# A change to a kernel

A Trainium2 kernel in Tile. Each change is traced through the code before it is run; then its result is given, and at the end why.

## The inputs

From the reference program:

~~~python
D_MODEL = 1024
BATCH = 1
SEQ = 2048
DEPTH = 1
CHUNK = 64
EPS = 1e-6
GDN_HEADS = 4
GDN_DK = 128
GDN_DV = 128
GDN_CONV = 4
GDN_QK = GDN_HEADS * GDN_DK
GDN_W = GDN_HEADS * GDN_DV
MLSTM_HEADS = 4
MLSTM_DH = 64
MLSTM_CONV = 4
MLSTM_W = MLSTM_HEADS * MLSTM_DH
S5_GROUPS = 16
S5_GROUP_CH = 16
S5_STATE = 64
S5_W = S5_GROUPS * S5_GROUP_CH
D_MIX = GDN_W + MLSTM_W + S5_W
D_FF = 2816
FFN_CONV = 3
IN_SPLITS = (GDN_QK, GDN_QK, GDN_W, GDN_W, GDN_HEADS, GDN_HEADS,
             MLSTM_W, MLSTM_W, MLSTM_W, MLSTM_W, MLSTM_HEADS, MLSTM_HEADS,
             S5_W)
D_IN = sum(IN_SPLITS)
kernel_name = 'hybrid_gdn_mlstm_s5_parallel_heads'
_first_inputs = setup_inputs
_narrow_inputs = setup_inputs
~~~

The reference program's inputs, by name, type and shape:

~~~text
x: float32 [1, 2048, 1024]
norm1_w: float32 [1, 1024]
w_in: float32 [1, 1024, 3344]
gdn_conv_w: float32 [1, 4, 1536]
gdn_a_log: float32 [1, 4]
gdn_dt_bias: float32 [1, 4]
gdn_norm_w: float32 [1, 128]
mlstm_conv_w: float32 [1, 4, 512]
mlstm_i_bias: float32 [1, 4]
mlstm_f_bias: float32 [1, 4]
mlstm_norm_w: float32 [1, 64]
s5_lam_re: float32 [1, 16, 64]
s5_lam_im: float32 [1, 16, 64]
s5_log_step: float32 [1, 16, 64]
s5_b_re: float32 [1, 16, 64, 16]
s5_b_im: float32 [1, 16, 64, 16]
s5_c_re: float32 [1, 16, 16, 64]
s5_c_im: float32 [1, 16, 16, 64]
s5_d: float32 [1, 256]
s5_w_glu: float32 [1, 256, 256]
w_out: float32 [1, 1024, 1024]
norm2_w: float32 [1, 1024]
w_up: float32 [1, 1024, 5632]
ffn_conv_w: float32 [1, 3, 5632]
ffn_conv_b: float32 [1, 5632]
w_down: float32 [1, 2816, 1024]
final_norm_w: float32 [1024]
~~~

## The kernel

This version passes the check below. Parts that the changes do not touch are left out, as marked.

~~~python
from contextlib import ExitStack
import concourse.bass as bass
import concourse.tile as tile
from concourse import mybir
from concourse._compat import with_exitstack
F32 = mybir.dt.float32
F32R = mybir.dt.float32r
I32 = mybir.dt.int32
AF = mybir.ActivationFunctionType
ALU = mybir.AluOpType
AX = mybir.AxisListType
SB = bass.MemoryType.SB
PSUM = bass.MemoryType.PSUM
DRAM = bass.MemoryType.DRAM
P = 128
L = 2048
DM = 1024
KD = DM // P
BT = 512
NB = L // BT
NCB = BT // P
H = 4
DFF = 2816
MF = DFF // P
HALF = 1024
# ... lines 26 to 32 left out
NRAW, NPART = 4, 8
# ... lines 34 to 37 left out
class Clock:
# ... lines 39 to 43 left out
        self.wr, self.rd, self.table, self.slots = {}, {}, None, {}
# ... lines 45 to 76 left out
        lo = ap.offset % ap.ap[0][0]
# ... lines 78 to 82 left out
        for k, (end, by) in log.get(name, {}).items():
# ... lines 84 to 121 left out
    def last(self, name):
        return max([0.0] + [v[0] for log in (self.wr, self.rd) for v in log.get(name, {}).values()])
    def tile(self, key, bufs, t):
        q = self.slots.setdefault(key, [])
        if len(q) >= bufs:
            self.rd[t.tensor.name] = {self.ALL: (self.last(q[-bufs]), None)}
        q.append(t.tensor.name)
    def slot(self, tag, bufs):
        q = self.slots.get(tag, [])
        return self.last(q[-bufs]) + self.SEM if len(q) >= bufs else 0.0
# ... lines 132 to 135 left out
        self.clock, self.key, self.eng = clock, key, eng
# ... lines 137 to 142 left out
class Pool:
    def __init__(self, clock, pool, name):
        self.clock, self.pool, self.name = clock, pool, name
    def tile(self, shape, dtype, **kw):
        t = self.pool.tile(shape, dtype, **kw)
        if "tag" in kw:
            self.clock.tile(kw["tag"], kw.get("bufs", 1), t)
        return t
# ... lines 151 to 153 left out
class Hybrid:
# ... lines 155 to 158 left out
        self.clock = Clock()
        self.V, self.A, self.G, self.T, self.S = (
            Engine(self.clock, k, e) for k, e in zip("VAGTS", (tc.nc.vector, tc.nc.scalar, tc.nc.gpsimd,
                                                               tc.nc.tensor, tc.nc.sync)))
# ... lines 163 to 173 left out
        V = self.V
        V.tensor_scalar(out=y.bitcast(I32), in0=x.bitcast(I32), scalar1=1, scalar2=None,
                        op0=ALU.logical_shift_right)
        V.tensor_scalar(out=y.bitcast(I32), in0=y.bitcast(I32), scalar1=-1, scalar2=0x5F3759DF,
                        op0=ALU.mult, op1=ALU.add)
        for _ in range(3):
# ... lines 180 to 183 left out
        V = self.V
        V.tensor_scalar(out=y, in0=x, scalar1=-88.0, scalar2=88.0, op0=ALU.max, op1=ALU.min)
        V.tensor_scalar(out=n, in0=y, scalar1=1.4426950408889634, scalar2=MAGIC, op0=ALU.mult, op1=ALU.add)
        V.tensor_scalar(out=n, in0=n, scalar1=MAGIC, scalar2=None, op0=ALU.subtract)
        V.scalar_tensor_tensor(out=r, in0=n, scalar=-0.693359375, in1=y, op0=ALU.mult, op1=ALU.add)
        V.scalar_tensor_tensor(out=r, in0=n, scalar=2.12194440e-4, in1=r, op0=ALU.mult, op1=ALU.add)
        V.tensor_scalar(out=q, in0=r, scalar1=1.0 / 5040, scalar2=None, op0=ALU.mult)
        for c in (1.0 / 720, 1.0 / 120, 1.0 / 24, 1.0 / 6, 0.5, 1.0):
            V.scalar_tensor_tensor(out=q, in0=q, scalar=c, in1=r, op0=ALU.add, op1=ALU.mult)
        V.tensor_scalar(out=i, in0=n, scalar1=127.0, scalar2=8388608.0, op0=ALU.add, op1=ALU.mult)
        V.scalar_tensor_tensor(out=y, in0=q, scalar=1.0, in1=i.bitcast(F32), op0=ALU.add, op1=ALU.mult)
    def setup(self):
        nc, ins, V, A, S = self.nc, self.ins, self.V, self.A, self.S
# ... lines 197 to 199 left out
        self.ps = self.pool("ps", space=PSUM, ctx=self.pctx)
        self.ident = cp.tile([P, P], F32, name="ident")
        S.dma_start(out=self.ident, in_=self.cst_d[C_ID])
    def params(self):
        nc, ins, V, A, S, cp = self.nc, self.ins, self.V, self.A, self.S, self.const
        rows = cp.tile([P, P], F32, name="rows", tag="rows", bufs=1)
        V.memset(rows, 0.0)
        S.dma_start(out=rows[0:8, :], in_=ins["norm1_w"].rearrange("o (k p) -> (o k) p", p=P))
        S.dma_start(out=rows[8:16, :], in_=ins["norm2_w"].rearrange("o (k p) -> (o k) p", p=P))
        S.dma_start(out=rows[16:64, :], in_=ins["gdn_conv_w"].rearrange("o t (i p) -> (o t i) p", p=P))
        S.dma_start(out=rows[64:80, :], in_=ins["mlstm_conv_w"].rearrange("o t (i p) -> (o t i) p", p=P))
        S.dma_start(out=rows[80:81, :], in_=ins["gdn_norm_w"])
        for e in range(2):
            S.dma_start(out=rows[81:82, e * 64:(e + 1) * 64], in_=ins["mlstm_norm_w"])
        S.dma_start(out=rows[82:84, :], in_=ins["s5_d"].rearrange("o (k p) -> (o k) p", p=P))
        for _ in range(2):
            self.w_load()
        cst = self.tp.tile([P, C_N - 1, P], F32, name="cst")
        S.dma_start(out=cst, in_=self.cst_d[1:].rearrange("c p f -> p c f"))
# ... lines 219 to 222 left out
        tp = self.ps.tile([P, 512], F32, tag="sd", bufs=3, name="tp")
        self.T.transpose(out=tp[:, 0:P], in_=rows, identity=self.ident)
        A.activation(out=par, in_=tp[:, 0:P], func=AF.Copy)
# ... lines 226 to 238 left out
        S.dma_start(out=self.gb[:, 4:8], in_=ins["gdn_dt_bias"].to_broadcast([P, 4]))
        S.dma_start(out=self.gb[:, 8:12], in_=ins["mlstm_i_bias"].to_broadcast([P, 4]))
        S.dma_start(out=self.gb[:, 12:16], in_=ins["mlstm_f_bias"].to_broadcast([P, 4]))
        self.al = cp.tile([P, 4], F32, name="al")
        S.dma_start(out=self.al, in_=ins["gdn_a_log"].to_broadcast([P, 4]))
# ... lines 244 to 248 left out
        self.mid_d = self.dram.tile([MF, P, L], F32, name="mid_d")
# ... lines 250 to 260 left out
        T, A, S, ins = self.T, self.A, self.S, self.ins
# ... lines 262 to 268 left out
            ps = self.ps.tile([P, 512], F32, tag="sd", bufs=3, name="psr")
            T.transpose(out=ps[:, 0:P], in_=r, identity=self.ident)
            A.activation(out=self.fpar[:, j, :], in_=ps[:, 0:44], func=AF.Copy)
    def split(self, hi, lo, w):
        self.A.activation(out=hi, in_=w, func=AF.Copy)
        self.G.tensor_tensor(out=lo, in0=w, in1=f32(hi), op=ALU.subtract)
    def mm(self, out, part, start, stop):
        lh, ll, rh, rl = part
        self.T.matmul(out=out, lhsT=lh, rhs=rh, start=start, stop=False)
        self.T.matmul(out=out, lhsT=lh, rhs=rl, start=False, stop=False)
        self.T.matmul(out=out, lhsT=ll, rhs=rh, start=False, stop=stop)
# ... lines 280 to 292 left out
        for tt in range(NCB):
# ... lines 294 to 302 left out
        self.Sst = [self.gp.tile([P, P], F32, tag=f"S{h}", bufs=2, name="S") for h in range(H)]
# ... lines 304 to 332 left out
    def w_split(self):
        while self.w_raw:
            yield self.w_raw[0], lambda: len(self.w_rdy) + self.w_two < 2, "wh", "wl"
            w = self.w_raw.pop(0)
            hi = self.wp.tile([P, KD, P], F32R, tag="wh", bufs=3, name="wh")
            lo = self.wp.tile([P, KD, P], F32R, tag="wl", bufs=3, name="wl")
# ... lines 339 to 343 left out
        self.S.dma_start(out=xt, in_=self.ins["x"][0, i * P:(i + 1) * P, :])
# ... lines 345 to 349 left out
        V = self.V
        V.tensor_tensor(out=t, in0=ss[:, :, 0], in1=ss[:, :, 1], op=ALU.add)
        V.tensor_scalar(out=t, in0=t, scalar1=1.0 / DM, scalar2=EPS, op0=ALU.mult, op1=ALU.add)
        self.rsqrt(out, t, ss[:, :, 0])
    def x_first(self):
        ss = self.xp.tile([P, NCB, 2], F32, tag="ss", bufs=2, name="ss")
        rs = self.xp.tile([P, 2, NCB], F32, tag="rs", bufs=2, name="rs")
        for t in range(NCB):
            junk = self.xp.tile([P, 512], F32, tag="junk", bufs=1, name="junk")
# ... lines 359 to 368 left out
    def x_prep(self, b):
        for tt in range(NCB):
            self.x_load(b * NCB + tt)
            yield 5.0 if b > 1 else 0.0
        ss = self.xp.tile([P, NCB, 2], F32, tag="ss", bufs=2, name="ss")
        rs = self.xp.tile([P, 2, NCB], F32, tag="rs", bufs=2, name="rs")
        for tt in range(NCB):
            junk = self.xp.tile([P, 512], F32, tag="junk", bufs=1, name="junk")
# ... lines 377 to 379 left out
        for tt in range(NCB):
# ... lines 381 to 385 left out
        ps = self.ps.tile([P, 4, P], F32, tag=psum[0], bufs=psum[1], name="psx")
# ... lines 387 to 389 left out
        self.A.activation(out=hi, in_=flat, func=AF.Copy, scale=wcol)
        self.V.scalar_tensor_tensor(out=lo, in0=flat, scalar=wcol, in1=f32(hi), op0=ALU.mult, op1=ALU.subtract)
    def norm1(self, n, ps, w):
        hi, lo = self.h_tiles()
# ... lines 394 to 407 left out
                [self.hp.tile([P, BT], F32R, tag=f"hl{k}", name="hl") for k in range(KD)])
    def norm_next(self, b, n):
        hi, lo = [], []
# ... lines 411 to 414 left out
        for k in range(KD):
            yield tags[k], lambda: self.kdone > k
            hi.append(self.hp.tile([P, BT], F32R, tag=f"hh{k}", name="hh"))
            lo.append(self.hp.tile([P, BT], F32R, tag=f"hl{k}", name="hl"))
# ... lines 419 to 422 left out
    def proj_next(self, ps, wh, wl):
        hi, lo = self.hT = self.hN
# ... lines 425 to 432 left out
        for j, (kind, i) in enumerate(ops):
# ... lines 434 to 443 left out
        for kind, i, ps, g in pr:
# ... lines 445 to 447 left out
    def proj(self, ps, wh, wl):
        hi, lo = self.hT
# ... lines 450 to 457 left out
        V = self.V
# ... lines 459 to 463 left out
        V.tensor_tensor(out=self.hcon, in0=self.halo, in1=tap(0, 3), op=ALU.mult)
# ... lines 465 to 467 left out
    def conv4(self, b, ps, ci, taps, out):
        V, A = self.V, self.A
# ... lines 470 to 473 left out
        acc = self.cv.tile([P, BT], F32, tag="acc", bufs=3, name="acc")
        A.activation(out=acc, in_=ps, func=AF.Copy, scale=taps[3])
# ... lines 476 to 487 left out
    def follow(self, b, kind, i, ps, st):
        A = self.A
        yield ps
        if kind in "qkv":
# ... lines 492 to 494 left out
            st["tiles"][i].append(t)
# ... lines 496 to 503 left out
        if kind in "gu":
            yield "acc"
            t = self.cv.tile([P, BT], F32, tag="acc", bufs=3, name="gu")
# ... lines 507 to 525 left out
        elif kind == "u":
# ... lines 527 to 530 left out
            if b == NB - 1 and i == 1:
                self.xctx.close()
                self.add_side(self.s5_part([(self.s5_run, (128, 128, 4)), (self.s5_glu, ())]))
    @staticmethod
    def ops_a(b):
        qkv = [[(n, h, 512 * j + h * P) for j, n in enumerate("qkv")] for h in range(H)]
        z = [[("z", h, 1536 + h * P)] for h in range(H)]
        m = [(n, j, 2056 + 256 * i + j * P) for i, n in enumerate(("mq", "mk", "mv", "mo")) for j in range(2)]
# ... lines 539 to 543 left out
    def main_a(self):
        self.posts = self.posted = self.drained = self.hblock = n = 0
        for b in range(NB):
            st = {"tiles": [[] for _ in range(H)], "z": [[] for _ in range(H)]}
            def take(kind, i, n):
                if kind == "q":
                    yield lambda: len(self.gdn_live) < 4
                if kind in "qz":
                    yield lambda: self.y_done > b * H + i - (Q_BUFS if kind == "q" else Z_BUFS)
                if kind == "mq" and i == 0:
                    yield lambda: not self.ml_busy
                    self.ml_busy = True
                    for nm in ("mk", "mv", "mo"):
                        st[nm] = self.mp.tile([P, 2, BT], F32, tag=nm, name=nm)
                yield lambda: self.w_rdy
                w = self.w_rdy.pop(0)
                if n == 0:
                    yield lambda: self.xdone >= b
                    yield tuple(self.xq)
                if b and kind == "g":
                    yield lambda: len(self.hN[1]) > 4
                tag = f"b{n % 3}"
                yield w[1], tag, lambda: self.drained >= n - 2
                return w, self.ps.tile([P, BT], F32, tag=tag, bufs=1, name="ps" + kind)
            def follow(kind, i, ps):
                self.add_side(self.post(self.follow(b, kind, i, ps, st)))
                if kind == "v":
                    self.gdn_live.append(Side(self.gdn(b, i, st["tiles"][i], st["z"][i], st)))
            ops = [op[:2] for op in self.ops_a(b)]
            last = ops[-2:] if b < NB - 1 else []
            for kind, i in ops[:len(ops) - len(last)]:
                w, ps = yield from take(kind, i, n)
                if kind == "g":
                    yield from self.norm1(n, ps, w) if b == 0 else self.proj_next(ps, *w)
                else:
                    yield from self.proj(ps, *w)
                n += 1
                follow(kind, i, ps)
            if last:
                yield from self.last_two(b, n, last, take, follow)
# ... lines 584 to 588 left out
        self.V.tensor_scalar(out=self.na, in0=self.na, scalar1=-1.0, scalar2=None, op0=ALU.mult)
    def gates(self, b, gs, gt):
        V, A, S, T = self.V, self.A, self.S, self.T
        gp = self.tp
        yield gs, "sd"
        pt = self.ps.tile([P, NCB, P], F32, tag="sd", bufs=3, name="pt")
# ... lines 595 to 598 left out
        tl = lambda nm, dt=F32, bufs=1, s=shp: gp.tile(s, dt, tag="G" + nm, bufs=bufs, name="G" + nm)
        y, ay, e, n, r, q, ii = tl("y"), tl("ay"), tl("e"), tl("n"), tl("r"), tl("q"), tl("ii", I32)
        bc = lambda a: a.unsqueeze(1).to_broadcast(shp)
        V.tensor_tensor(out=y, in0=pt[:, :, 0:16], in1=bc(self.gb), op=ALU.add)
# ... lines 603 to 645 left out
        V.tensor_tensor(out=acol.rearrange("p (c h) -> p c h", h=H), in0=y[:, :, 8:12],
                        in1=bcum.rearrange("p (c h) -> p c h", h=H), op=ALU.subtract)
# ... lines 648 to 668 left out
    def gdn(self, b, h, tiles, gz, gt):
# ... lines 670 to 677 left out
        big = lambda nm, bufs=2: gp.tile(sh, F32, tag="g_" + nm, bufs=bufs, name="g_" + nm)
        sm = lambda nm, n=NCB: gp.tile([P, n], F32, tag="s_" + nm, bufs=3, name="s_" + nm)
        side = lambda nm: self.ps.tile(sh, F32, tag="sd", bufs=3, name="sd_" + nm)
        hside = lambda nm: side(nm).rearrange("p c t -> p (c t)")[:, 0:256].rearrange("p (c t) -> p c t", c=NCB)
# ... lines 682 to 684 left out
        E = big("E")
# ... lines 686 to 692 left out
        D, DT = big("D"), big("DT", 3)
        for c in range(NCB):
            V.scalar_tensor_tensor(out=D[:, c, :], in0=E[:, c, :], scalar=gc[:, c:c + 1],
                                   in1=self.cst[C_CAPD], op0=ALU.subtract, op1=ALU.min, reverse0=True)
        e3 = sm("e3")
        V.tensor_tensor(out=e3, in0=E[:, :, P - 1], in1=gc, op=ALU.subtract)
        egc = sm("egc")
        ssq = sm("ssq", 2 * NCB)
        mkj = lambda: gp.tile([P, P], F32, tag="junk", bufs=1, name="junk")
        A.activation(out=e3, in_=e3, func=AF.Exp)
        A.activation(out=egc, in_=gc, func=AF.Exp)
        A.activation(out=D, in_=D, func=AF.Exp)
        junk = mkj()
        for c in range(NCB):
            A.activation(out=junk, in_=pk[:, c, :], func=AF.Square, accum_out=ssq[:, c:c + 1])
        kdec = big("kdec", 3)
# ... lines 709 to 713 left out
        for c in range(NCB):
            V.scalar_tensor_tensor(out=DT[:, c, :], in0=E[:, c, :], scalar=gc[:, c:c + 1],
                                   in1=self.cst[C_CAPT], op0=ALU.subtract, op1=ALU.min)
        junk = mkj()
        for c in range(NCB):
            A.activation(out=junk, in_=pq[:, c, :], func=AF.Square, accum_out=ssq[:, NCB + c:NCB + c + 1])
# ... lines 720 to 732 left out
        M = D
        for c in range(NCB):
            V.scalar_tensor_tensor(out=M[:, c, :], in0=gk[:, c, :], scalar=b2[:, c:c + 1], in1=D[:, c, :],
                                   op0=ALU.mult, op1=ALU.mult)
        Ti = big("T")
# ... lines 738 to 755 left out
        V.tensor_tensor(out=Ti, in0=mask(C_ID), in1=Ti, op=ALU.subtract)
# ... lines 757 to 759 left out
        Vi = big("V", 3)
# ... lines 761 to 765 left out
        for lev in range(1, NM):
# ... lines 767 to 775 left out
            W = gp.tile([P, NCB, 64], F32, tag="g_W", bufs=2, name="g_W")
            V.tensor_tensor(out=W, in0=pw, in1=self.upm[lev].unsqueeze(1).to_broadcast([P, NCB, 64]),
# ... lines 778 to 780 left out
            yield W, Ti, "sd"
            p1 = hside("p1")
            for c in range(NCB):
                T.matmul(out=p1[:, c, :], lhsT=Ti[:, c, :], rhs=W[:, c, :], start=True, stop=True)
            V.tensor_tensor(out=half(Vi, 1), in0=half(Vi, 1), in1=flat(p1), op=ALU.subtract)
# ... lines 786 to 794 left out
        W = gp.tile([P, NCB, 64], F32, tag="g_W", bufs=2, name="g_W")
        V.tensor_copy(out=W, in_=pw)
        yield W, Ti, "sd"
        p1 = side("p1")
        for c in range(NCB):
            T.matmul(out=p1[0:64, c, 0:64], lhsT=Ti[:, c, 0:64], rhs=W[:, c, :], start=True, stop=True)
# ... lines 801 to 822 left out
        self.Sst[h] = states.pop()
# ... lines 824 to 832 left out
        junk = mkj()
        for c in range(NCB):
            A.activation(out=junk, in_=po[:, c, :], func=AF.Square, accum_out=so[:, c:c + 1])
# ... lines 836 to 852 left out
    def mlstm(self, b, kT, vT, og, gt):
        V, A, G, T, S = self.V, self.A, self.G, self.T, self.S
        mp = self.mp
        tl = lambda nm, s, bufs=1: mp.tile(s, F32, tag="m_" + nm, bufs=bufs, name="m_" + nm)
# ... lines 857 to 864 left out
        for c in range(NCB):
            cc = slice(c * P, (c + 1) * P)
            hc = slice(c * H, (c + 1) * H)
# ... lines 868 to 880 left out
            V.tensor_tensor(out=ex[:, 0, :], in0=ac, in1=Ml, op=ALU.subtract)
            V.tensor_tensor(out=ex[:, 1, :], in0=mst, in1=Ml, op=ALU.subtract)
            mc = tl("mc", [P, H])
            V.tensor_tensor(out=mc, in0=gt["cmc"][:, hc], in1=mst, op=ALU.max)
            V.tensor_tensor(out=ex[:, 2, :], in0=mst, in1=mc, op=ALU.subtract)
            V.scalar_tensor_tensor(out=ex[:, 3, :], in0=mc, scalar=-1.0, in1=gt["bcum"][:, hc],
                                   op0=ALU.mult, op1=ALU.subtract)
# ... lines 888 to 893 left out
            for h in range(H):
                V.scalar_tensor_tensor(out=Dm[:, h, :], in0=Mr[:, h, :], scalar=ac[:, h:h + 1],
                                       in1=self.cst[C_CAPT], op0=ALU.subtract, op1=ALU.min, reverse0=True)
# ... lines 897 to 927 left out
            for h in range(H):
                j, e = divmod(h, 2)
                sl = slice(64 * e, 64 * e + 64)
                V.scalar_tensor_tensor(out=self.Cst[sl, j, :], in0=self.Cst[sl, j, :], scalar=ex[sl, 1, h:h + 1],
                                       in1=pu3[sl, j, 65 * e:65 * e + 65], op0=ALU.mult, op1=ALU.add)
            dn = tl("dn", [P, H])
            V.scalar_tensor_tensor(out=dn, in0=t1[:, :, 64], scalar=-1.0, in1=t1[:, :, 64],
                                   op0=ALU.mult, op1=ALU.max)
            V.tensor_tensor(out=dn, in0=dn, in1=ex[:, 3, :], op=ALU.max)
            V.reciprocal(out=dn, in_=dn)
            Hc = vT[:, :, cc].rearrange("p j (e d) -> p j e d", e=2)
            dn4 = dn.rearrange("p (j e) -> p j e", e=2).unsqueeze(3).to_broadcast([P, 2, 2, 64])
# ... lines 940 to 965 left out
    def s5_setup(self, pool):
        V, A, G, T, S, ins = self.V, self.A, self.G, self.T, self.S, self.ins
        NG = 16
        tl = lambda nm, s, dt=F32: pool.tile(s, dt, tag="t_" + nm, name="t_" + nm)
        tt = lambda o, a, b, op: V.tensor_tensor(out=o, in0=a, in1=b, op=op)
        ts = lambda o, a, c1, op0, c2=None, op1=None: (
            V.tensor_scalar(out=o, in0=a, scalar1=c1, scalar2=None, op0=op0) if op1 is None else
            V.tensor_scalar(out=o, in0=a, scalar1=c1, scalar2=c2, op0=op0, op1=op1))
        stt = lambda o, a, c, b, op0, op1: V.scalar_tensor_tensor(out=o, in0=a, scalar=c, in1=b, op0=op0, op1=op1)
        M, AD, SB = ALU.mult, ALU.add, ALU.subtract
        rows = tl("rows", [P, P])
        V.memset(rows, 0.0)
        for i, nm in enumerate(("s5_lam_re", "s5_lam_im", "s5_log_step")):
            for e in range(2):
                S.dma_start(out=rows[16 * i:16 * i + 16, 64 * e:64 * e + 64], in_=ins[nm][0])
        ctk = lambda nm: pool.tile([P, 4, P], F32, tag="t_ctk", bufs=2, name=nm)
        ct = ctk("t_ct")
        for i in range(2):
            for j, (a, b) in enumerate((("s5_c_re", "s5_c_im"), ("s5_c_im", "s5_c_re"))):
# ... lines 985 to 1095 left out
        NQ = 4
        for q0 in range(0, NG, NQ):
            sl = slice(q0, q0 + NQ)
            bq = lambda x: x[:, sl].unsqueeze(2).to_broadcast([P, NQ, 16])
            qt = lambda nm, n: pool.tile([P, NQ, n, 16], F32, tag="t_" + nm, bufs=2, name="t_" + nm)
            CA, IT = qt("CA", 9), qt("IT", 8)
            yield {"V": LEAD, "G": LEAD}
            for k in range(9):
                todo = [(V, CA[:, :, k, :], C1, C2, x1)]
                if k < 8:
                    todo.append((G, IT[:, :, 7 - k, :], BB1, BB2, x2))
                for e, o, p1, p2, xx in todo:
# ... lines 1108 to 1112 left out
            for g0 in range(0, NQ, 4):
# ... lines 1114 to 1116 left out
                for g in range(g0, g0 + 4):
                    T.transpose(out=pi[:, g - g0, :], in_=IT[:, g].rearrange("p t h -> p (t h)"), identity=self.ident)
                for g in range(g0, g0 + 4):
                    T.matmul(out=pk[0:16, g - g0, :], lhsT=BB1[:, q0 + g, :],
                             rhs=CA[:, g, 0:8, :].rearrange("p m j -> p (m j)"), start=True, stop=True)
                A.activation(out=IT[:, g0:g0 + 4].rearrange("p g t h -> p g (t h)"), in_=pi, func=AF.Copy)
# ... lines 1123 to 1125 left out
                for t in range(8):
                    S.dma_start(out=self.toep_d[16 * t:16 * t + 16, q0 + g0:q0 + g0 + 4, 16 * t:P],
# ... lines 1128 to 1133 left out
        c0, s0 = cs, si
        for k in range(3):
            tt(a, c0, c0, M)
            tt(b_, s0, s0, M)
            tt(z, c0, s0, M)
            tt(self.c8, a, b_, SB)
            ts(self.s8, z, 2.0, M)
            c0, s0 = self.c8, self.s8
# ... lines 1142 to 1144 left out
        for i in range(2):
# ... lines 1146 to 1151 left out
            while k <= 16:
# ... lines 1153 to 1169 left out
    def s5_first(self):
        self.xctx.close()
        c = ExitStack()
        yield from self.s5_setup(self.pool("s5s", side="right", ctx=c))
        c.close()
        self.x_pool()
        yield from self.x_prep(1)
    def s5_run(self, ep, n0, N, QG):
        V, A, G, T, S = self.V, self.A, self.G, self.T, self.S
        M, AD, SB = ALU.mult, ALU.add, ALU.subtract
        more = n0 + N < L // 8
        W = N + 1 if more else N
        NI = -(-W // 16)
        tl = lambda nm, b=1, w=N: ep.tile([P, QG, w], F32, tag="e_" + nm, bufs=b, name="e_" + nm)
        chunks = lambda d, g: d[16 * g:16 * g + 16, :, n0:n0 + N].rearrange("h t n -> t h n")
        def table(nm, b, w, d, g0):
            t = tl(nm, b, w)
            S.dma_start(out=t, in_=d[:, g0:g0 + QG, :])
            return t
        def load(g0):
            U = tl("U", 2)
            for g in range(QG):
                S.dma_start(out=U[:, g, :], in_=chunks(self.u_d, g0 + g))
            return U, table("inj", 2, P, self.inj_d, g0), table("rot", 1, 64, self.rot_d, g0)
        yield 1.0
        nxt = load(0)
        for g0 in range(0, 16, QG):
            U, inj, rot = nxt
            toep, ca = table("toep", 1, P, self.toep_d, g0), table("ca", 1, P, self.ca_d, g0)
            yield rot, "e_X"
            Cr, Sr, x1, x2, Z, X = [tl(nm, 1, NI * 16) for nm in ("Cr", "Sr", "x1", "x2", "Z", "X")]
            i0 = n0 // 16
            sq = [P, NI, 16]
            for g in range(QG):
                v = lambda t: t[:, g, :].rearrange("p (i j) -> p i j", j=16)
                hi = [rot[:, g, 32 + 16 * e + i0:32 + 16 * e + i0 + NI].unsqueeze(2).to_broadcast(sq)
                      for e in range(2)]
                lo = [rot[:, g, 16 * e:16 + 16 * e].unsqueeze(1).to_broadcast(sq) for e in range(2)]
                for e, o, a1, a2, t1, t2, op in ((V, Cr, 0, 1, x1, x2, SB), (G, Sr, 1, 0, Z, X, AD)):
                    e.tensor_tensor(out=v(t1), in0=hi[0], in1=lo[a1], op=M)
                    e.tensor_tensor(out=v(t2), in0=hi[1], in1=lo[a2], op=M)
                    e.tensor_tensor(out=v(o), in0=v(t1), in1=v(t2), op=op)
            yield Cr, Sr, U, inj, "sd"
            if g0 + QG < 16:
                nxt = load(g0 + QG)
            pi = self.ps.tile([P, QG, N], F32, tag="sd", bufs=3, name="pi")
            for g in range(QG):
                T.matmul(out=pi[:, g, :], lhsT=inj[:, g, :], rhs=U[:, g, :], start=True, stop=True)
# ... lines 1218 to 1220 left out
            V.tensor_copy(out=Z[:, :, 0], in_=self.s5c[:, g0:g0 + QG])
            V.tensor_tensor(out=Z[:, :, 1:W], in0=pi[:, :, 0:W - 1], in1=Cr[:, :, 1:W], op=M)
            yield sw
            V.tensor_tensor(out=x1[:, :, 1:W], in0=sw[:, :, 0:W - 1], in1=Sr[:, :, 1:W], op=M)
            V.tensor_tensor(out=Z[:, :, 1:W], in0=Z[:, :, 1:W], in1=x1[:, :, 1:W], op=AD)
            for g in range(QG):
                V.tensor_tensor_scan(out=X[:, g, 0:W], data0=self.r8[:, g0 + g:g0 + g + 1].to_broadcast([P, W]),
                                     data1=Z[:, g, 0:W], initial=0.0, op0=M, op1=AD)
            if more:
                V.tensor_copy(out=self.s5c[:, g0:g0 + QG], in_=X[:, :, N])
# ... lines 1231 to 1240 left out
            for g in range(QG):
                T.matmul(out=py[:, g, :], lhsT=toep[:, g, :], rhs=U[:, g, :], start=True, stop=False)
# ... lines 1243 to 1245 left out
            for g in range(QG):
                S.dma_start(out=chunks(self.ys_d, g0 + g), in_=X[:, g, 0:N])
    def s5_glu(self, ep):
        V, A, T, S = self.V, self.A, self.T, self.S
        NH = 128
# ... lines 1251 to 1253 left out
        for nh in range(2):
            ns = slice(nh * NH, (nh + 1) * NH)
            us, gs = [], []
            for hf in range(2):
                u = ep.tile([P, 8, NH], F32, tag="e_u", bufs=2, name="e_u")
                y = ep.tile([P, 8, NH], F32, tag="e_y", bufs=2, name="e_y")
                S.dma_start(out=u, in_=self.u_d[P * hf:P * hf + P, :, ns])
                S.dma_start(out=y, in_=self.ys_d[P * hf:P * hf + P, :, ns])
# ... lines 1262 to 1264 left out
            for hf in range(2):
                V.scalar_tensor_tensor(out=gs[hf], in0=us[hf], scalar=self.s5d[hf], in1=gs[hf],
                                       op0=ALU.mult, op1=ALU.add)
                A.activation(out=gs[hf], in_=gs[hf], func=AF.Gelu)
# ... lines 1269 to 1284 left out
    def s5_part(self, parts):
        yield lambda: not self.s5_busy
        self.s5_busy = True
        for part, args in parts:
            c = ExitStack()
            yield from part(self.pool("s5e", ctx=c), *args)
            c.close()
        self.s5_busy = False
    def w_out_load(self, wo, st):
# ... lines 1294 to 1300 left out
        for k in range(KD):
            yield raw[0]
            w = raw.pop(0)
            wh = wo.tile([P, DM], F32R, name=f"woh{k}")
            wl = wo.tile([P, DM], F32R, name=f"wol{k}")
            self.A.activation(out=wh, in_=w, func=AF.Copy)
            (self.V if k % 2 else self.G).tensor_tensor(out=wl, in0=w, in1=f32(wh), op=ALU.subtract)
            self.wout.append((wh, wl))
            if k + 2 < KD:
                load(k + 2)
    def out_prod(self, xs, y):
        yh, yl = y
        for c in range(2):
            tag = "big"
# ... lines 1315 to 1319 left out
            cc = slice(c * 512, (c + 1) * 512)
            for k in range(KD):
                yield lambda: len(self.wout) > k
                wh, wl = self.wout[k]
                yield wl
                self.mm(ps, (yh[:, k, :], yl[:, k, :], wh[:, cc], wl[:, cc]), k == 0, k == KD - 1)
# ... lines 1326 to 1328 left out
        return xs.pop(0)
    def mixed(self):
        return self.y_done == NB * H and self.ml_done == NB and len(self.wout) == KD
    def ffn_pools(self):
# ... lines 1333 to 1336 left out
        self.bufs = {"big": 5, "sd": 3, "y": 1, "yh": 2, "yl": 2}
# ... lines 1338 to 1341 left out
        self.add_side(self.first_build())
    def out_proj(self):
# ... lines 1344 to 1347 left out
        def y_ahead():
            for i in range(n):
# ... lines 1350 to 1354 left out
                yh, yl = [oe.tile([P, KD, P], F32R, tag=nm, bufs=2, name=nm) for nm in ("yh", "yl")]
                self.split(yh, yl, y)
                ys.append((yh, yl))
        def x_ahead():
            for i in range(n):
                yield lambda: i == 0 or i - 1 in free or self.early is not None
                if self.early is None:
                    x = oe.tile([P, DM], F32, tag="xe", bufs=1, name="xe")
                else:
                    if self.early < 0:
                        self.early = i
                        self.add_side(again(i))
# ... lines 1367 to 1369 left out
                xs.append((x, self.early is not None))
        def after(i, x, late, junk):
            yield x
            S.dma_start(out=self.x2_d[i * P:(i + 1) * P, :], in_=x)
            ss = self.ss2[:, i:i + 1, :]
            self.square_sums(x, ss[:, 0, :], junk)
            read.add(i)
            if late:
                yield ss, 0.3
                rs = self.op.tile([P, 2], F32, tag="n_rs", bufs=4, name="n_rs")
                self.inv_rms(rs[:, 0:1], ss, rs[:, 1:2])
                yield rs
                yield from self.norm2(i, x, rs[:, 0:1])
            free.add(i)
        def again(e):
# ... lines 1385 to 1388 left out
            for i in range(e):
# ... lines 1390 to 1392 left out
                yield from self.norm2(i, x, rs[:, 0, i:i + 1])
        self.normed = set()
        self.add_side(y_ahead())
        self.add_side(x_ahead())
        for i in range(n):
            yield lambda: ys or self.early is None and self.mixed()
            if self.early is None and self.mixed():
                self.ffn_pools()
                self.early = -1
            yield lambda: ys
            y = ys.pop(0)
            x, late = yield from self.out_prod(xs, y)
            self.add_side(after(i, x, late, y[1].rearrange("p k t -> p (k t)")[:, 0:512]))
        yield lambda: self.built
    def norm2(self, i, x, r):
        self.A.activation(out=x, in_=x, func=AF.Copy, scale=r)
        for j in range(0, KD, 4):
            yield x, "sd"
            ps = self.ps.tile([P, 4, P], F32, tag="sd", bufs=3, name="psx")
            for k in range(4):
                self.T.transpose(out=ps[:, k, :], in_=x[:, (j + k) * P:(j + k + 1) * P], identity=self.ident)
            h = self.op.tile([P, 4, P], F32, tag="n_h", bufs=2, name="n_h")
            w = self.par[:, 8 + j:12 + j].unsqueeze(2).to_broadcast([P, 4, P])
            self.V.tensor_tensor(out=h, in0=ps, in1=w, op=ALU.mult)
            self.S.dma_start(out=self.h2_d[j:j + 4, :, i * P:(i + 1) * P].rearrange("k p t -> p k t"), in_=h)
        self.normed.add(i)
    def operands(self, pool, n):
        return [[pool.tile([P, 4, BT], F32R, name=f"b{e}{o}") for e in "hl"] for o in range(n)]
    def put(self, o, j, x, cols=slice(0, BT)):
        hi, lo = [t[:, j, cols] for t in self.bq[o]]
        self.A.activation(out=hi, in_=x, func=AF.Copy)
        self.V.tensor_tensor(out=lo, in0=x, in1=f32(hi), op=ALU.subtract)
    def h_part(self, x, hf, j, kh, n, cols=slice(0, BT)):
# ... lines 1426 to 1458 stand in the diff
                x = self.h_part(tile(), 0, j, 1, n)
                yield x
                self.put(5 + n, j, x)
        self.rest = True
    def ffn_plan(self):
        self.todo = []
        self.loads = []
        for hf in range(L // HALF):
# ... lines 1467 to 1475 stand in the diff
            self.raw_load()
    def raw_load(self):
        if not self.loads:
# ... lines 1479 to 1485 stand in the diff
        self.raws.append(t)
    def split_part(self, w):
        hi, lo = [self.fq.tile([P, 4, P], F32R, tag="f_" + nm, bufs=NPART, name="f_" + nm) for nm in ("ph", "pl")]
        self.split(hi, lo, w)
        self.parts.append((hi, lo))
        self.ring -= 1
    def make(self):
# ... lines 1493 to 1500 stand in the diff
            self.raw_load()
            return
        gate, up = self.raws[0:2]
        a11, a12, a21, a22 = gate[:, 0:4, :], gate[:, 4:8, :], up[:, 0:4, :], up[:, 4:8, :]
        if j == 0:
            self.split_part(a11)
        elif j == 1:
            self.s1, self.s2 = [self.fu.tile([P, 4, P], F32, tag="f_" + nm, bufs=2, name="f_" + nm)
                                for nm in ("S1", "S2")]
            G.tensor_tensor(out=self.s1, in0=a21, in1=a22, op=ALU.add)
            G.tensor_tensor(out=self.s2, in0=self.s1, in1=a11, op=ALU.subtract)
            self.split_part(self.s2)
        elif j == 2:
            self.split_part(self.s1)
        elif j == 3:
            G.tensor_tensor(out=a21, in0=a11, in1=a21, op=ALU.subtract)
            self.split_part(a21)
        elif j == 4:
            self.split_part(a22)
        elif j == 5:
            self.split_part(a12)
        else:
            G.tensor_tensor(out=self.s2, in0=a12, in1=self.s2, op=ALU.subtract)
            self.split_part(self.s2)
            self.raws = self.raws[2:]
            for _ in range(2):
                self.raw_load()
    def bank(self):
        tag = min(self.bufs, key=lambda n: self.clock.slot(n, self.bufs[n]))
        yield tag
        return self.ps.tile([P, BT], F32, tag=tag, bufs=self.bufs[tag], name="psf")
    def up_pair(self, hf, i):
        V, A, S = self.V, self.A, self.S
        fu = self.fu
        add = lambda o, ps, b: V.tensor_tensor(out=o, in0=ps, in1=b, op=ALU.add)
        tile = lambda nm, n, w=BT: fu.tile([P, w], F32, tag="f_" + nm, bufs=n, name="f_" + nm)
        def prod(o):
            ps = yield from self.bank()
            hi, lo = self.parts.pop(0)
            bh, bl = self.bq[o]
            yield lo, bl
            yield from self.mm3(ps, [(hi[:, k, :], lo[:, k, :], bh[:, k, :], bl[:, k, :]) for k in range(4)])
            self.ring += 1
# ... lines 1544 to 1555 left out
        def mid(ga, up, n):
            A.activation(out=ga, in_=ga, func=AF.Silu)
            V.tensor_tensor(out=ga, in0=ga, in1=up, op=ALU.mult)
            t0 = hf * HALF + n * BT
            S.dma_start(out=self.mid_d[i, :, t0:t0 + BT], in_=ga)
# ... lines 1561 to 1564 left out
        g, u = i, MF + i
        ps = yield from prod(0)
        s1 = tile("s1", 2)
        A.activation(out=s1, in_=ps, func=AF.Copy)
        self.make()
        ps = yield from prod(1)
        u2 = tile("u2", 1)
        add(u2, ps, s1)
        self.make()
        ps = yield from prod(2)
        w5 = tile("w5", 1)
        add(w5, ps, u2)
        self.make()
        ps = yield from prod(3)
        u3 = tile("u3", 1)
        add(u3, ps, u2)
        r22 = raw(ps, w5)
        self.make()
        ps = yield from prod(4)
        yield lambda: self.rest
        r21 = raw(ps, u3)
        up1 = conv(r21, u)
        up2 = conv(r22, u)
        self.make()
        ps = yield from prod(5)
        ga1 = conv(raw(ps, s1), g)
        mid(ga1, up1, 0)
        self.make()
        ps = yield from prod(6)
# ... lines 1594 to 1600 stand in the diff
        raw, mids = {}, {}
        def load(m):
            x = dn.tile([P, BT], F32, tag="d_x", bufs=3, name="d_x")
# ... lines 1604 to 1619 stand in the diff
            rs = dn.tile([P, 2], F32, tag="d_rs", bufs=4, name="d_rs")
            yield ss
            self.inv_rms(rs[:, 0:1], ss[:, t:t + 1, :], rs[:, 1:2])
            yield rs
            for c in range(2):
                a = acc[t, c]
# ... lines 1626 to 1672 stand in the diff
        self.bq += self.operands(self.fq, 2)
        self.fnw = self.fq.tile([P, DM], F32, name="fnw")
        S.dma_start(out=self.fnw, in_=self.ins["final_norm_w"].unsqueeze(0).to_broadcast([P, DM]))
        self.halo2 = self.fq.tile([P, 44, 2], F32, name="f_halo")
        self.V.memset(self.halo2, 0.0)
        NH, NQ = L // HALF, HALF // BT
        for hf in range(NH):
            with ExitStack() as c:
                self.fu = self.pool("fu", side="right", ctx=c)
                while len(self.parts) < NPART - 1:
                    self.make()
                if hf == 0:
                    self.rest = False
                    self.add_side(self.rest_build(lambda: self.fu.tile([P, BT], F32, tag="f_cv", bufs=5, name="f_cv")))
                else:
# ... lines 1688 to 1700 stand in the diff
    def active(self):
        return self.misc + self.gdn_live[:3] + self.ml_live
    def ready(self, sd, now):
        t = 0.0
        for n in sd.needs:
            if callable(n):
                if not n():
                    return None
            elif isinstance(n, str):
                t = max(t, self.clock.slot(n, self.bufs[n]))
            elif isinstance(n, dict):
                t = max([t] + [self.clock.free[e] - v for e, v in n.items()])
            elif isinstance(n, float):
                t = max(t, sd.at + n)
            else:
                t = max(t, self.clock.written(n))
        return t
    def step(self, sd):
        self.cur = sd
        try:
            y = next(sd.gen)
        except StopIteration:
            for q in (self.gdn_live, self.ml_live, self.misc):
                if sd in q:
                    q.remove(sd)
            return False
        sd.needs = y if isinstance(y, tuple) else (y,)
        sd.at = max(self.now, self.clock.free["T"])
        return True
    def drive(self, main=None, cond=lambda: True):
        main = Side(main) if main else None
        while main or (self.active() and cond()):
            now = self.now = max(self.now, self.clock.free["T"])
            best, at = None, None
            for sd in self.active() + ([main] if main else []):
                r = self.ready(sd, now)
                if r is not None and (best is None or r < at):
# ... lines 1738 to 1742 left out
            if not self.step(best) and best is main:
# ... lines 1744 to 1746 left out
    def run(self):
        self.now = 0.0
        self.bufs = {"b0": 1, "b1": 1, "b2": 1, "sd": 3, "sq0": 1, "sq1": 1, "e_X": 1, "acc": 3, "wh": 3, "wl": 3,
# ... lines 1750 to 1761 left out
        self.add_side(self.w_split())
# ... lines 1763 to 1766 left out
        self.rctx, c, self.wctx, self.octx = [ExitStack() for _ in range(4)]
        wo = self.pool("wo", side="right", ctx=c)
        self.oe = self.pool("oe", side="right", ctx=c)
        self.add_side(self.w_out_load(wo, self.pool("ws", side="right", ctx=self.wctx)))
# ... lines 1771 to 1774 left out
        self.bufs = {"big": 5, "sd": 3}
# ... lines 1776 to 1778 left out
def kernel_body(ctx: ExitStack, tc: tile.TileContext, *aps, dbg=None):
    names = _INS
    ins = dict(zip(names, aps[:len(names)]))
# ... lines 1782 to 1810 left out
def kernel(**inputs):
# ... lines 1812 to 1814 left out
    from concourse import mybir as _mybir
    from concourse.bass_utils import run_bass_kernel_spmd as _run
    nc = _bacc.Bacc("TRN2", target_bir_lowering=False, num_devices=1)
    arrays, args = {}, []
    for name in _INS + ["const"]:
        a = _constants() if name == "const" else _np.ascontiguousarray(inputs[name])
        arrays[f"in_{name}_dram"] = a
        args.append(nc.dram_tensor(f"in_{name}_dram", a.shape, _mybir.dt.from_np(a.dtype), kind="ExternalInput").ap())
    for i, (shape, dtype) in enumerate(_OUTS):
        dt = _mybir.dt.from_np(_np.dtype(dtype))
        args.append(nc.dram_tensor(f"out_{i}_dram", shape, dt, kind="ExternalOutput").ap())
# ... lines 1826 to 1830 left out
~~~

## The check

Each version is built for the chip and then run in the instruction-level simulator with its race detector on. The run must end, and the outputs must be finite and agree with the reference within bounds. A version can fail by a data race, a semaphore race, a deadlock, NaN or inf, wrong values, a read of memory that it has not written, or a refusal by the build. The simulator fills memory that was never written with NaN and refuses most reads of bytes that still belong to an earlier tile. Tile gives a tile its slot at its first write; tiles of one tag take their slots in the order in which the code first writes them, while other ready work may be reordered; a deadlock over slots is found when the kernel is built. The race detector takes semaphore waits and drains, with what follows from them, as order. Queue order serves between TensorE's matmuls and transposes, except in the row-tile case below; on another engine it does not order a compute instruction's write after an earlier compute instruction's read, whatever the distance. It also counts as data races, when nothing orders them, two engines on one PSUM bank and 32-partition quadrant, reads included; two matmuls from different row tiles of one tiling mode into one bank and quadrant; and two Pool instructions in which different Q7 cores both read or both write the same 16 partitions, the cores being counted from each operand's start partition. A wait on an engine's compute instruction covers its earlier compute instructions. Most reads of SBUF or PSUM bytes last written under another tensor's name are refused, padding included.

## Change 1, to the kernel above

~~~diff
--- before.py
+++ after.py
@@ -1426,33 +1426,27 @@
         t0 = hf * HALF + n * BT
         self.S.dma_start(out=x, in_=self.h2_d[4 * kh + j, :, t0 + cols.start:t0 + cols.stop])
         return x
-    def build(self, hf, tile):
-        sub = lambda o, a, b: self.V.tensor_tensor(out=o, in0=a, in1=b, op=ALU.subtract)
-        W = BT // 2
+    def build(self, hf, tile, W):
+        V = self.V
         for j in range(4):
-            for cols in (slice(0, W), slice(W, BT)):
-                b11, b12, b21, b22 = [self.h_part(tile(W), hf, j, kh, n, cols) for kh in range(2) for n in range(2)]
-                yield b11, b12, b21, b22
-                t3 = tile(W)
-                sub(t3, b22, b12)
-                self.put(3, j, t3, cols)
+            for c0 in range(0, BT, W):
+                cols = slice(c0, c0 + W)
+                b11, b12, b21, b22 = [self.h_part(tile(), hf, j, kh, n, cols) for kh in range(2) for n in range(2)]
+                yield b12, b22
                 self.put(0, j, b11, cols)
-                sub(b12, b12, b11)
-                yield b12
-                self.put(2, j, b12, cols)
                 if len(self.bq) > 5:
                     self.put(5, j, b21, cols)
                     self.put(6, j, b22, cols)
-                sub(b22, b22, b12)
-                yield b22
-                self.put(1, j, b22, cols)
-                sub(b21, b21, b22)
-                self.put(4, j, b21, cols)
-                yield b21
+                V.tensor_tensor(out=b22, in0=b22, in1=b12, op=ALU.subtract)
+                V.tensor_tensor(out=b12, in0=b12, in1=b11, op=ALU.subtract)
+                V.tensor_tensor(out=b11, in0=b22, in1=b11, op=ALU.add)
+                V.tensor_tensor(out=b21, in0=b21, in1=b11, op=ALU.subtract)
+                for o, x in ((3, b22), (2, b12), (1, b11), (4, b21)):
+                    self.put(o, j, x, cols)
         self.built = True
     def first_build(self):
         yield lambda: all(i in self.normed for i in range(HALF // P))
-        yield from self.build(0, lambda w: self.op.tile([P, w], F32, tag="n_b", bufs=5, name="n_b"))
+        yield from self.build(0, lambda: self.op.tile([P, BT // 2], F32, tag="n_b", bufs=8, name="n_b"), BT // 2)
     def rest_build(self, tile):
         for n in range(2):
             for j in range(4):
@@ -1467,9 +1461,9 @@
             for i in range(MF):
                 self.todo += [("U", j) for j in range(7)]
                 self.loads += [("U", i), ("U", MF + i)]
-            for _ in range(HALF // BT):
-                self.todo += [("D", 0)] * MF
-                self.loads += [("D", m) for m in range(MF)]
+            for q in range(HALF // BT):
+                self.todo += [("M", 0)] + [("D", 0)] * MF
+                self.loads += [("M", hf * HALF + q * BT)] + [("D", m) for m in range(MF)]
         self.raws, self.parts, self.ring = [], [], NPART
         self.built = False
         for _ in range(NRAW):
@@ -1479,7 +1473,10 @@
             return
         kind, m = self.loads.pop(0)
         t = self.fw.tile([P, KD, P], F32, tag="f_wr", bufs=NRAW, name="f_wr")
-        if kind == "U":
+        if kind == "M":
+            self.S.dma_start(out=t.rearrange("p (m k) c -> p m (k c)", m=2),
+                             in_=self.mid_d[0:2, :, m:m + BT].rearrange("m p t -> p m t"))
+        elif kind == "U":
             self.S.dma_start(out=t, in_=self.ins["w_up"][0][:, m * P:(m + 1) * P].rearrange("(k p) c -> p k c", p=P))
         else:
             self.S.dma_start(out=t.rearrange("p k c -> p (k c)"), in_=self.ins["w_down"][0][m * P:(m + 1) * P, :])
@@ -1493,8 +1490,11 @@
         if not self.todo or self.ring < (1 if self.todo[0][0] == "U" else 2):
             return
         G = self.G
-        kind, j = self.todo.pop(0)
-        if kind == "D":
+        kind, j = self.todo[0]
+        if kind == "U" and self.fu is None:
+            return
+        self.todo.pop(0)
+        if kind != "U":
             w = self.raws.pop(0)
             for c in range(2):
                 self.split_part(w[:, 4 * c:4 * c + 4, :])
@@ -1594,7 +1594,7 @@
         ga2 = conv(raw(ps, w5), g)
         mid(ga2, up2, 1)
         self.make()
-    def down(self, blk, dn, more):
+    def down(self, blk, dn):
         V, A, S = self.V, self.A, self.S
         NT, t0 = BT // P, blk * BT
         ps, acc = {}, {}
@@ -1604,16 +1604,15 @@
             S.dma_start(out=x, in_=self.mid_d[m, :, t0:t0 + BT])
             raw[m] = x
         def split(m):
-            hi, lo = [dn.tile([P, BT], F32R, tag="d_" + nm, bufs=4, name="d_" + nm) for nm in "hl"]
+            hi, lo = mids[m] = [dn.tile([P, BT], F32R, tag="d_" + nm, bufs=4, name="d_" + nm) for nm in "hl"]
             x = raw.pop(m)
             A.activation(out=hi, in_=x, func=AF.Copy)
             V.tensor_tensor(out=lo, in0=x, in1=f32(hi), op=ALU.subtract)
-            mids[m] = (hi, lo)
             if m + 3 < MF:
                 load(m + 3)
         def acc_load(t):
             for c in range(2):
-                a = acc[t, c] = dn.tile([P, BT], F32, tag="d_a", bufs=6, name="d_a")
+                a = acc[t, c] = dn.tile([P, BT], F32, tag="d_a", bufs=8, name="d_a")
                 S.dma_start(out=a, in_=self.x2_d[t0 + t * P:t0 + (t + 1) * P, c * BT:(c + 1) * BT])
         ss = dn.tile([P, NT, 2], F32, tag="d_ss", bufs=2, name="d_ss")
         def final(t):
@@ -1626,47 +1625,45 @@
                 V.scalar_tensor_tensor(out=a, in0=a, scalar=rs[:, 0:1], in1=self.fnw[:, c * BT:(c + 1) * BT],
                                        op0=ALU.mult, op1=ALU.mult)
                 S.dma_start(out=self.out[0, t0 + t * P:t0 + (t + 1) * P, c * BT:(c + 1) * BT], in_=a)
-            if t + 3 < NT:
-                acc_load(t + 3)
-        for m in range(3):
+        for m in range(2, 5):
             load(m)
+        while len(self.parts) < 6:
+            self.make()
+        take = lambda n: [self.parts.pop(0) for _ in range(n)]
         for m in range(2):
-            split(m)
-        while len(self.parts) < 4:
-            self.make()
-        for g0 in range(0, MF, 2):
-            last = g0 + 2 == MF
-            w = [[self.parts[2 * q + c] for c in range(2)] for q in range(2)]
-            self.parts = self.parts[4:]
-            if g0 == MF - 6:
+            mids[m] = [x.rearrange("p k c -> p (k c)") for x in self.parts.pop(0)]
+        groups = [[0], [1]] + [[m, m + 1] for m in range(2, MF, 2)]
+        for gi, ms in enumerate(groups):
+            nxt = [m for m in groups[gi + 1] if m > 1] if gi + 1 < len(groups) else []
+            while len(self.parts) < 2 * len(ms):
+                self.make()
+            w = [take(2) for _ in ms]
+            if ms[-1] == MF - 5:
                 yield lambda: self.built
-                for t in range(3):
+                for t in range(NT):
                     acc_load(t)
             for t in range(NT):
                 tt = slice(t * P, (t + 1) * P)
                 for c in range(2):
-                    if g0 == 0:
-                        tag = min(self.bufs, key=lambda n: self.clock.slot(n, self.bufs[n]))
+                    if gi == 0:
+                        tag = "sd" if len(ps) < 3 else "big"
                         yield tag
                         ps[t, c] = self.ps.tile([P, BT], F32, tag=tag, bufs=self.bufs[tag], name="psd")
-                    yield mids[g0 + 1][1], w[1][1][1]
-                    for q in range(2):
-                        hi, lo = mids[g0 + q]
-                        wh, wl = [x.rearrange("p k c -> p (k c)") for x in w[q][c]]
-                        self.mm(ps[t, c], (hi[:, tt], lo[:, tt], wh, wl), g0 + q == 0, g0 + q == MF - 1)
-                    if last:
-                        yield lambda: (t, c) in acc
+                    yield mids[ms[-1]][1], w[-1][1][1]
+                    for m, parts in zip(ms, w):
+                        hi, lo = mids[m]
+                        wh, wl = [x.rearrange("p k c -> p (k c)") for x in parts[c]]
+                        self.mm(ps[t, c], (hi[:, tt], lo[:, tt], wh, wl), m == 0, m == MF - 1)
+                    if gi == len(groups) - 1:
                         a = acc[t, c]
                         V.tensor_tensor(out=a, in0=a, in1=ps[t, c], op=ALU.add)
-                        junk = dn.tile([P, BT], F32, tag="d_junk", bufs=1, name="d_junk")
-                        A.activation(out=junk, in_=a, func=AF.Square, accum_out=ss[:, t, c:c + 1])
+                        A.activation(out=ps[t, c], in_=a, func=AF.Square, accum_out=ss[:, t, c:c + 1])
                         if c:
                             self.add_side(final(t))
-                    elif t < 2:
-                        split(g0 + 2 + t) if c == 0 else self.make()
-                    elif last and more:
-                        self.make()
-            self.ring += 4
+                    elif c and nxt:
+                        split(nxt.pop(0))
+                    self.make()
+            self.ring += 2 * len(ms) + (gi < 2)
     def ffn(self):
         S = self.S
         self.fq = self.pool("fq", ctx=self.rctx)
@@ -1688,13 +1685,14 @@
                     yield lambda: self.built
                 for i in range(MF):
                     yield from self.up_pair(hf, i)
+                self.fu = None
             with ExitStack() as c:
                 dn = self.pool("dn", side="right", ctx=c)
                 if hf + 1 < NH:
                     self.built = False
-                    self.add_side(self.build(hf + 1, lambda w: dn.tile([P, BT], F32, tag="d_a", bufs=6, name="d_b")[:, 0:w]))
+                    self.add_side(self.build(hf + 1, lambda: dn.tile([P, BT], F32, tag="d_a", bufs=8, name="d_b"), BT))
                 for q in range(NQ):
-                    yield from self.down(hf * NQ + q, dn, q + 1 < NQ)
+                    yield from self.down(hf * NQ + q, dn)
                 yield lambda: not any(sd.gen.__name__ == "final" for sd in self.misc)
     def add_side(self, gen, first=False):
         self.misc.insert(0 if first else len(self.misc), Side(gen))
~~~

### Trace

1. The hunks, in order.
 - `build`: gains `W`, takes four tiles per trip (tag n_b or d_a), reorders the Strassen-like sums, in place, and yields once per trip.
 - `first_build`: n_b goes from 5 to 8 buffers of [P, 256] F32.
 - `ffn_plan`: one "M" entry goes before each 22 "D" entries, with an "M" load of offset `hf * HALF + q * BT`.
 - `raw_load`: an "M" load fills an f_wr tile from `mid_d[0:2]`.
 - `make`: peeks, and returns for "U" when `self.fu is None`; "M" splits like "D".
 - `down`: mids 0 and 1 come from `parts`; groups are [0], [1], [2,3]...[20,21]; d_a goes from 6 to 8; PSUM tags are fixed at 3 sd and 5 big; the Square writes into PSUM; `make` runs after each (t, c); the ring credit changes.
 - `ffn`: `self.fu = None` after the up pairs; `build` and `down` calls change.

2. Algebra of `build`. Old: op3 = b22-b12; op0 = b11; op2 = b12-b11; op1 = b22-(b12-b11); op4 = b21-op1. New: b22 becomes b22-b12 (op3), b12 becomes b12-b11 (op2), b11 becomes op3+b11 = b22-b12+b11 (op1), b21 becomes b21-op1 (op4). The puts of 0, 5 and 6 precede the overwrites in program order, so Tile's tracked dependencies hold them. Values agree.

3. Does `build` read its loads before they exist? The old code yielded on all four tiles; the new one yields on b12, b22. A yield only steers the Python order; Tile derives the semaphore waits from the accesses. That closes it.

4. The "M" load. The f_wr tile is [P, 8, 128]; `p (m k) c -> p m (k c)` with m=2 gives [P, 2, 512]. The source is [2, P, 512] rearranged to [P, 2, 512]. Shapes agree; dim 0 of the SBUF side is the partition. `make` splits `w[:, 0:4, :]` (m=0) and `w[:, 4:8, :]` (m=1) into two parts, each [P,4,128] hi/lo. `down` pops them and flattens to [P, 512]. Columns are the token offset inside the block, matching `hi[:, tt]`. Offset: blk = hf*2+q, t0 = blk*512 = hf*1024 + q*512. Agrees.

5. Is the M load issued before its `mid_d` rows are written? Loads for hf 0 are 44 U, then M. With NRAW=4 raws, the M for q=0 is issued when the U pair before the last retires: after i=20's pair is released the two loads are pair i=21 plus... In detail: the initial 4 loads are pairs 0 and 1. Pair i's j==6 loads pair i+2, so j=6 of pair 20 loads M and D0. That make runs while up_pair is at about i=19 or 20, since parts run 7 ahead. `mid_d[0:2]` was written in up_pair 0 for both n, long before in program order. The DRAM tile is Tile-tracked, so read-after-write is ordered. The M for q=1 comes later still. For hf=1, M is loaded after up_pair 0 of hf=1 also: it is preceded by 44 U loads. Closed by `self.loads += [("M", ...)]` following the U entries.

6. Can U of hf=1 be made while `fu` is None or a stale pool? Guarded by `if kind == "U" and self.fu is None: return`. During hf 0's up pairs, can U of hf 1 be reached? 46 D/M entries lie between. In `down` q=1's tail, make returns. Does the raw_load for U matter? It uses `fw`, not `fu`. Is `self.fu` defined before the first make? ffn sets it before its `while`. If `make` was called earlier the old code would have touched fu too; j==0 alone does not. The lines where `self.fu` might be read earlier are unprinted or absent; every printed call to `make` follows the assignment.

7. The loop `while len(self.parts) < NPART - 1` at hf=1: needs 7 parts. Run the ring. Start ring 8; 7 makes leave ring 1, parts 7. Each up_pair: 7 prods each +1 ring and 7 makes. `prod` adds before make, so ring ≥2 at a U make, a spare of 1. Invariant: ring + len(parts) + held = 8. At the end of up pairs of hf 0, the tail makes are M or D needing ring ≥ 2: prod gives ring 2 → D takes 2 → ring 0, next prod ring 1, make returns, and so on. Total 154 pops; parts can end at 6, 7 or 8, ring the complement. Odd parity is a question: before `down`, parts plus ring = 8. U entries number 154, all popped. So the parts left are M/D only, hence an even count: 6 or 8. `while len(self.parts) < 6: make()`: with nothing held, parts 4 gives ring 4, so it proceeds. Closed.

8. `down` ring. Pop the two M parts: held 2 (ring not credited yet). Then gi=0: needs 2 parts of D0; held becomes 4. Total: M 2 + D0 2. At gi=0's end, ring += 2 + 1 = 3. gi=1: ring += 3. So M 2 + D 4 = 6 credited over two groups. Right: m=0's part is free after gi 0. In gi ≥ 2: 4 held, 4 credited. Can `while len(self.parts) < 2*len(ms)` spin for ever? At gi=1 before take: held M1 part 1; parts+ring = 7. If parts <2, ring ≥6, make works. At gi≥2: parts+ring=8; parts below 4 means ring ≥5 and make works. It needs `todo` to hold D: entries are exact, 22 D per q. Make pops `raws`: each pop triggers a raw_load (`self.raw_load()`/`return` follow), so raws stay supplied.
 At the tail, make within gi=last pulls the next M and its Ds: for q=0 → q=1's M, parts up to ≤ ring. For q=1 of hf 0, next kind U: returns. Then parts 0 and ring 8 at hf=1. Good: 7 makes possible. For hf=1's q=1, todo empty: returns.

9. Slots of f_ph/f_pl, 8 buffers. Is a new part written into the slot of one still to be read? A new part takes a free slot, and Tile orders it after the reads of the tile that held it. The danger is a read issued after that in program order, which the new part would have to wait for. M1 is used through gi=1; ring credit after gi 0 is 3: M0, D0's two. Parts in order: M0, M1, D0a, D0b, D1a, D1b, D2a, D2b. After gi 0 three new parts are permitted, and the slots of M0, D0a and D0b are free. M1 is still read in gi=1. make for D needs ring ≥ 2 and writes 2 parts: the 9th and the 10th, into two of those three slots. During gi=1 `self.make()` runs after the first (t,c): is ring ≥2 then? Ring after gi 0 is initial ring + 3. With all 8 parts made, ring 0 becomes 3. The first make in gi=1 splits D3's two parts, on two of the slots of M0, D0a and D0b, while seven more (t,c) matmuls of gi=1 still read M1. If parts total only 6 at entry, gi 0's makes fill the other two first (ring 2), and the state at gi=1 is the same.

10. Does that truly conflict? Matmuls of m=1 at (0,0) read `hi[:, 0:128]` of M1. Then make emits split_part writing a new tile "ph". The slot is given at first write from those that are free; M1's is not among them, since release depends on all accessors, including the seven later matmuls. Those matmuls come later in program order, on TensorE, and wait on D1 parts and M1 only. Tile's release depends on all accessors of the whole trace, so M1's slot stays held until those matmuls end. Do the matmuls depend on the split? They read M1 and D1a/b, already split, and ps tiles already held. The split sits on ScalarE and GpSimd queues. In gi=1, ScalarE also has `split(nxt.pop(0))` for mids 2, 3, emitted after; not needed by gi=1's matmuls. So the wait resolves: ScalarE's split needs only slots last read in gi=0, then goes on. No cycle.

11. Is the same true of D1a/D1b? The second make in gi=1 sees ring 3-2=1 <2 and returns. So only two slots are reused in gi=1, and none of them is M1's, D1a's or D1b's. After gi=1, ring is 1+3=4, matching gi≥2's four reads. Next reuse: parts 11..14 on the four slots then free, those of M1, D1a and D1b among them, all fully read. Steady. At gi≥2, after credits ring ≤4, save after the last group of q=1, and the freed slots are the oldest. Fine.

12. mids: "d_h"/"d_l" 4 buffers. Splits: gi 0's next is [1], filtered to m>1, so none; gi 1's nxt is [2,3], split at t=0 and 1, c=1. gi≥2 splits the next pair. Live: 4 tiles. load prefetch: `range(2,5)` loads 2, 3, 4 in 3 d_x slots; split(2) loads 5 and so on to 21. Order of slots matches. mids 2,3 exist before gi=2. Closed.

13. acc loads: `ms[-1] == MF - 5` = 17; groups [16,17] end in 17, so it is met. 8 d_a tiles are allocated after `yield lambda: self.built`. `build` uses d_a too: 4 per trip at W=512, four trips, done before acc_load in program order. For q=1, the 8 slots wait on `final` stores of q=0; if some `final` side is still pending, its reads of the old a precede in the engine sense? Tile release covers accessors even when emitted later, but order of engine queues could matter. gi of group [16,17] in q=1 is long after; final needs only `ss` and `rs` written. Closed practically. `ss` d_ss has 2 buffers.

14. The Square into `ps[t, c]`: output F32 in PSUM from an SBUF input, accum_out in SBUF. ScalarE may write 4-byte dtypes to PSUM. It follows VectorE's read of the same bank by a write-after-read edge. Legal.

15. PSUM tags: 8 tiles, 3 sd and 5 big, all 8 banks. Tags "y"/"yh"/"yl" were in `self.bufs` earlier; `run` resets to `{"big": 5, "sd": 3}` on a printed line. With all 8 banks held, does any side need one? `build` uses none; `final` none; norm2 is done. Fixed tags fill sd for the first three, then big. Fine.

16. The hf=1 `build` side writes `bq` while `down` runs; `put` for `len(self.bq) > 5` covers 5 and 6. The up pairs that read bq precede. `self.built` starts False for hf=1 and `down` q=0 waits at m=17 on it; the build side needs only d_a slots, all free. In hf=1, built stays True.

17. Space. n_b goes from 5 to 8 KiB (+3); d_a from 12 to 16 KiB, d_junk's 2 KiB is dropped (+2 net). Pool totals cannot be formed from the printed lines.

18. Weighing. Values, ring, slots and DRAM order all close. The riskiest new access is M1's slot reuse, closed by Tile's release waiting on every accessor and by matmuls not needing that split. Residual risk lies in space and in a scheduling cycle. The forecast is a pass.

Verdict before the run: it passes the check (chance of passing: 77 in 100).

### Result

The version passed the check. It also gave the right result on a Trainium2 chip.

## Why change 1 passed

A near version deadlocked:

~~~text
DeadlockException: Deadlock detected!
Tile psd_17855 (needed by I-17856, InstMatmult from kernel.py::141) is waiting for a slot of tag 'sd' of pool 'ps2' (bufs=3); all of that tag's slots are held by psd_17839, psd_17847, psd_17851.
Tile f_ph_17866 (needed by I-17868, InstActivation from kernel.py::141) is waiting for a slot of tag 'f_ph' (without tag= or offset=, a tile's tag is its name) of pool 'fq' (bufs=8); all of that tag's slots are held by f_ph_17650, f_ph_17654, f_ph_17690, f_ph_17694, f_ph_17744, f_ph_17748, f_ph_17802, f_ph_17806.
[cut]
~~~

From that version to this one:

~~~diff
--- before.py
+++ after.py
@@ -1647,5 +1647,5 @@
                 for c in range(2):
                     if gi == 0:
-                        tag = min(self.bufs, key=lambda n: self.clock.slot(n, self.bufs[n]))
+                        tag = "sd" if len(ps) < 3 else "big"
                         yield tag
                         ps[t, c] = self.ps.tile([P, BT], F32, tag=tag, bufs=self.bufs[tag], name="psd")
~~~

Each block needs eight live accumulators, and the pool offers exactly three `sd` and five `big` slots. `tag = "sd" if len(ps) < 3 else "big"` deals them three and five.

The near version differs only there: `min(..., key=lambda n: self.clock.slot(...))`. `slot` rests on `self.last(q[-bufs])`, the latest access logged so far. An accumulator used once in group `[0]` looks finished, though groups up to `[20, 21]` still add to it. The estimate can therefore pick `sd` a fourth time. The message shows that: `psd_17855` waits for `sd`, held by three other `psd` tiles. Those are released only after their last accesses, which follow matmuls that the code places after the blocked one. The rule is in the message: a tag's slots are all held.

`f_ph_17866` is likely a consequence. At four ids per tile with its three matmuls, its number fits the first `make` of group `[1]`, needing a slot such as that of the block's first `M` part, whose readers include the blocked matmuls into `psd_17855`.

The `min` line also stood in the passing kernel. No printed line protected it; likely its timings happened to favour `big` in time. Groups of one `m` likely moved them.

The trace in hindsight. The forecast was right. Step 15 holds the deciding fact, "Fixed tags fill sd for the first three, then big", but never asks what the removed `min` would do. Step 18's "riskiest new access is M1's slot reuse" misplaces the risk: the near run first lists an accumulator slot, and the `f_ph` wait is likely secondary. Steps 9 to 11 recount correctly: ring 3, then 1, then 4. Step 5 is wrong that `mid_d[0:2]` is written in up_pair 0: `self.mid_d[i, :, t0:t0 + BT]` writes row 1 in up_pair 1, which is still long before the `M` load, so its conclusion stands. Step 7's "6 or 8" narrows to 8: the last up pair makes four two-part entries, leaving ring 0. Step 13's "Closed practically" rested on a guess about pending `final` sides, and step 17 left space open; the pass settles both for the build, and the chip run gave the right result.

To carry over. When accumulators stay live across groups and fill every PSUM slot, check that the tag choice counts live tiles per tag; a clock of accesses logged so far cannot see uses still to come.
